# A change to a kernel

A Trainium2 kernel in raw Bass for eight cores. Each change is traced through the code before it is run; then its result is given, and at the end why.

## The inputs

From the reference program:

~~~python
D_MODEL = 1024
BATCH = 2
SEQ = 16384
DEPTH = 2
DEC_BATCH = 8
DEC_SEQ = 16
PAST_LEN = 1024
CHUNK = 64
WINDOW = 128
N_WIN_CHUNKS = WINDOW // CHUNK
HEAD_DIM = 64
N_Q_HEADS = 8
N_KV_HEADS = 2
GROUP = N_Q_HEADS // N_KV_HEADS
ATTN_WIDTH = N_Q_HEADS * HEAD_DIM
KV_WIDTH = N_KV_HEADS * HEAD_DIM
POOL_WINDOWS = (2, 4, 8, 16)
N_POOL_GROUPS = 4
POOL_WIDTH = 512
POOL_GROUP_DIM = POOL_WIDTH // N_POOL_GROUPS
POOL_MAXW = max(POOL_WINDOWS)
POOL_HIST = POOL_MAXW - 1
N_BRANCHES = 2
IN_WIDTH = ATTN_WIDTH + 2 * KV_WIDTH + POOL_WIDTH + N_BRANCHES * D_MODEL
D_FF = 2816
CONV_WIDTH = 3
CONV_HIST = CONV_WIDTH - 1
EPS = 1e-6
NEG_INF = -1e30
kernel_name = "hybrid_streaming_swa_pool_convffn_step"
def setup_inputs(seed: int = 0) -> dict:
    key = jax.random.key(seed)
    ks = jax.random.split(key, 24)
    def nrm(k, shape, scale):
        return jax.random.normal(k, shape, jnp.float32) * scale
    return {
        'x_prompt': nrm(ks[0], (BATCH, SEQ, D_MODEL), 1.0),
        'x_sample': nrm(ks[1], (DEC_BATCH, DEC_SEQ, D_MODEL), 1.0),
        'cache_k': nrm(ks[2], (DEPTH, DEC_BATCH, WINDOW, N_KV_HEADS, HEAD_DIM), 1.0),
        'cache_v': nrm(ks[3], (DEPTH, DEC_BATCH, WINDOW, N_KV_HEADS, HEAD_DIM), 1.0),
        'state_pool': nrm(ks[4], (DEPTH, DEC_BATCH, POOL_HIST, POOL_WIDTH), 1.0),
        'state_conv': nrm(ks[5], (DEPTH, DEC_BATCH, CONV_HIST, 2 * D_FF), 1.0),
        'norm_mix': 1.0 + nrm(ks[6], (DEPTH, D_MODEL), 0.05),
        'w_in': nrm(ks[7], (DEPTH, D_MODEL, IN_WIDTH), D_MODEL ** -0.5),
        'q_norm': 1.0 + nrm(ks[8], (DEPTH, HEAD_DIM), 0.05),
        'k_norm': 1.0 + nrm(ks[9], (DEPTH, HEAD_DIM), 0.05),
        'sinks': nrm(ks[10], (DEPTH, N_Q_HEADS), 1.0),
        'w_pool': nrm(ks[11], (DEPTH, N_POOL_GROUPS, POOL_GROUP_DIM, POOL_GROUP_DIM), POOL_GROUP_DIM ** -0.5),
        'pool_scale': 1.0 + nrm(ks[12], (DEPTH, POOL_WIDTH), 0.05),
        'w_br_attn': nrm(ks[13], (DEPTH, ATTN_WIDTH, D_MODEL), ATTN_WIDTH ** -0.5),
        'w_br_pool': nrm(ks[14], (DEPTH, POOL_WIDTH, D_MODEL), POOL_WIDTH ** -0.5),
        'gate_bias': nrm(ks[15], (DEPTH, N_BRANCHES, D_MODEL), 0.01),
        'w_out': nrm(ks[16], (DEPTH, D_MODEL, D_MODEL), D_MODEL ** -0.5),
        'norm_ffn': 1.0 + nrm(ks[17], (DEPTH, D_MODEL), 0.05),
        'w_up': nrm(ks[18], (DEPTH, D_MODEL, 2 * D_FF), D_MODEL ** -0.5),
        'conv_w': nrm(ks[19], (DEPTH, CONV_WIDTH, 2 * D_FF), CONV_WIDTH ** -0.5),
        'conv_b': nrm(ks[20], (DEPTH, 2 * D_FF), 0.01),
        'w_down': nrm(ks[21], (DEPTH, D_FF, D_MODEL), D_FF ** -0.5),
    }
~~~

## The kernel

This version passes the check below. Parts that the changes do not touch are left out, as marked.

~~~python
from contextlib import ExitStack
import numpy as np
import concourse.bass as bass
import concourse.mybir as mybir
from concourse.bass_utils import run_bass_kernel_spmd
F32 = mybir.dt.float32
BF16 = mybir.dt.bfloat16
ACTF = mybir.ActivationFunctionType
ALU = mybir.AluOpType
NCORES = 8
D = 1024
KT = 8
OWN = 4096
HALO = 384
TS = 16
TP = HALO + OWN
TT = TP + TS
EPS = 1e-6
DFF = 2816
NCH = 44
NJ = 22
PVL = 222
NXS = 4
NFG = 9
FW = 480
N0 = HALO + TS
NE = 194 + TS
MIX_UNITS = [("kv", 2048), ("q", 4096), ("pin", 4096), ("eg0", 4096), ("eg1", 4096), ("eg2", 4096), ("eg3", 4096),
             ("bra", 4096), ("brp", 4096), ("out0", 4096), ("out1", 4096)]
FFN_UNITS = [(f"up{f}", 4096) for f in range(11)] + [(f"dn{u}", 4096 if u < 5 else 2048) for u in range(6)]
UNITS = MIX_UNITS + FFN_UNITS
SIZE = dict(UNITS)
NU = len(UNITS)
UIDX = {n: i for i, (n, _) in enumerate(UNITS)}
OFF_G = [0, 8]
OFF_GB = 16
OFF_PS = 32
OFF_CW = [36, 80, 124]
OFF_CB = 168
OFF_GQ = 212
OFF_GK = 213
OFF_SK = 214
class Banks:
    def __init__(self, n=8):
        self.n = n
        self.clock = 0
        self.rel = {b: b - n for b in range(n)}
        self.busy = set()
        self.old = {}
    def get(self):
        b = min((b for b in range(self.n) if b not in self.busy), key=lambda x: self.rel[x])
        self.busy.add(b)
        return b
    def pair(self):
        c = [b for b in range(0, self.n, 2) if b not in self.busy and b + 1 not in self.busy]
        if not c:
            c = [b for b in range(self.n - 1) if b not in self.busy and b + 1 not in self.busy]
        b = min(c, key=lambda x: max(self.rel[x], self.rel[x + 1]))
        self.busy |= {b, b + 1}
        return b
    def put(self, *bs):
        for b in bs:
            self.clock += 1
            self.busy.discard(b)
            self.rel[b] = self.clock
# ... lines 66 to 71 left out
def mixer_groups(l):
# ... lines 73 to 82 left out
    g.f0 = None if l == 0 else 2
    gs.append(g)
    t = HALO if l == 0 else HALO + 128
    for i in range(1, 9):
# ... lines 87 to 93 left out
        t += g.N
        gs.append(g)
    assert t == TP
    return gs
def ffn_groups(l):
# ... lines 99 to 103 left out
    for i in range(NFG):
# ... lines 105 to 114 left out
        if g.samp:
            g.nsegs.append((g.n + 4, g.n + 4 + TS, TP))
            g.osegs.append((g.n + 2, g.n + 2 + TS, TP))
        g.zero = (g.n + 2, g.n + 4) if g.samp else None
        t += g.n
        gs.append(g)
    assert t == TP
    return gs
class Slots:
    def __init__(self):
        self.n = 0
        self.ends = {}
    def take(self, ended_by, slot=None):
        if slot is None:
            slot = self.n % NXS
            self.n += 1
        prev = self.ends.get(slot)
        self.ends[slot] = (f"xs{slot}", ended_by) if ended_by[0] == "st" else ("dve_xn", ended_by)
        return slot, prev
def order_of_work(mg, fg, nm):
    sl = Slots()
    out = []
    add = out.append
    ncast = [0]
    def cast():
        if ncast[0] < len(CASTS):
            add(("cast", ncast[0]))
            ncast[0] += 1
    def load(J, p, slot=None):
        J.slot[p], prev = sl.take((J.k, 2 * p + 1), slot)
        add(("load", J, p, prev))
    def rload(g, p, slot=None):
        g.slot[p], prev = sl.take(("st", g.k, p), slot)
        add(("rload", g, p, prev))
    def loads(J):
        for p in range(4):
            load(J, p)
    def scales(J):
        add(("root", J))
        for p in range(4):
            add(("scale", J, p))
    def projections(G, pooled=True):
        vs = [("v", G, t) for t in list(range(len(G.tiles))) + (["s"] if G.samp else [])]
        def p(j):
            return [("pin", G, j), ("win", G, j)] if pooled else []
        def d(j):
            return [("dT", G, j)] if pooled else []
        def q(c):
            return [("qk", G, c), ("sq", G, c)]
        return [q("k") + ([] if pooled else vs), p(3) + q(0) + [("rms", G, "k")], p(2) + q(1) + [("rms", G, 0)], p(1) + q(2) + [("rms", G, 1)] + d(3),
                q(3) + [("rms", G, 2)] + p(0), (vs[:2] if pooled else []) + [("rms", G, 3)] + (vs[2:] if pooled else []), d(2) + d(1) + d(0)
                + ([("pins", G)] if G.samp else []) + [("state", G)]]
    def att(G):
        n = len(G.att)
        steps = [[] for _ in range(2 * n + 1)]
        for a in range(n):
            steps[2 * a].append(("S", G, a))
            steps[2 * a + 1].append(("PV", G, a))
            steps[2 * a + 2].insert(0, ("T", G, a))
        return steps
    def att_close(*Gs):
        A = [(G, a) for G in Gs for a in range(len(G.att))]
        steps = []
        for i in range(len(A) + 2):
            steps.append(([("T",) + A[i - 2]] if 0 <= i - 2 < len(A) else []) + ([("PV",) + A[i - 1]] if 0 <= i - 1 < len(A) else [])
                         + ([("S",) + A[i]] if i < len(A) else []))
        return steps
    def mixer(l, i, steps):
        G, last = mg[l][i], i == 8
        job = nm[l, "f", 0] if last else nm[l, "m", i + 2] if 1 <= i <= 6 else None
        steps = list(steps)
        if last:
            for n in ("up0", "up1", "up2"):
                add(("wload", l, n))
        if job is not None:
            loads(job)
        for m in range(KT):
            add(("E", G, m))
            if steps:
                out.extend(steps.pop(0))
            if m in (1, 3, 5) and 1 <= i <= 7:
                cast()
            if job is not None:
                if 1 <= m <= 4:
                    add(("stat", job, m - 1))
                if m == 5:
                    add(("fold2", job))
                if m == 6:
                    add(("fold3", job))
            if last and m in (1, 3, 5):
                add(("wload", l, f"up{(m + 5) // 2}"))
                add(("wload", l, f"up{(m + 11) // 2}"))
        if last:
            add(("wload", l, "up9"))
            add(("wload", l, "up10"))
        if job is not None:
            scales(job)
        for p in range(4):
            rload(G, p)
        add(("F", G, 0, 0))
        while steps:
            out.extend(steps.pop(0))
        add(("F", G, 0, 1))
        for c in range(4):
            add(("Fx", G, c))
        add(("F", G, 1, 0))
        for c in range(4, 8):
            add(("Fx", G, c))
    def ffn_up(l, g, mid):
        for j in range(NJ):
            add(("up", g, j, 0))
            add(("up", g, j, 1))
            if j > 0:
                add(("gelu", g, j - 1))
            mid(j)
        add(("gelu", g, NJ - 1))
        if g.last or g.samp:
            add(("cstate", g))
    def ffn_down(l, g, job):
        add(("dn", g, 0, 0, 16))
        if job is not None:
            scales(job)
        for c in range(1, 4):
            add(("dn", g, c, 0, 16))
        for c in range(4):
            add(("dn", g, c, 16, NJ))
        for p in range(4):
            rload(g, p)
        for c in range(4):
            add(("dnx", g, c))
        for c in range(4, 8):
            add(("dn", g, c, 0, NJ))
        for c in range(4, 8):
            add(("dnx", g, c))
    def head():
        G0, G1, G2 = mg[0][0:3]
        n0, n1, n2 = (nm[0, "m", i] for i in range(3))
        for p in range(4):
            add(("x2k", n0, p))
        scales(n0)
        add(("xe", G0))
        for p in range(4):
            add(("x2k", n1, p))
        out.extend([("qk", G0, "k"), ("root", n1), ("sq", G0, "k"), ("scale", n1, 0)])
        out.extend([("v", G0, t) for t in (0, 1, 2, "s")])
        out.extend([("scale", n1, 1), ("scale", n1, 2), ("scale", n1, 3), ("rms", G0, "k")])
        for p in range(4):
            load(n2, p)
        for c in range(4):
            out.extend([("qk", G0, c), ("sq", G0, c)] + ([("rms", G0, c - 1)] if c else []))
        out.extend([("qk", G1, "k"), ("sq", G1, "k"), ("rms", G0, 3), ("v", G1, 0), ("v", G1, 1), ("rms", G1, "k"), ("v", G1, 2), ("v", G1, 3)])
        steps = att_close(G0)
        add(("wpt", 0))
        for c in range(4):
            out.extend([("qk", G1, c), ("sq", G1, c)] + ([("rms", G1, c - 1)] if c else []))
            out.extend(steps.pop(0))
            add(("stat", n2, c))
        for j in (3, 2, 1, 0):
            out.extend([("pin", G0, j), ("win", G0, j)])
            if j == 3:
                add(("rms", G1, 3))
        out.extend(steps.pop(0))
        add(("fold2", n2))
        steps = att_close(G1)
        for j in (3, 2, 1):
            out.extend([("pin", G1, j), ("win", G1, j)])
            out.extend(steps.pop(0))
            add(("dT", G0, j))
        add(("fold3", n2))
        scales(n2)
        add(("dT", G0, 0))
        out.extend([("qk", G2, "k"), ("sq", G2, "k"), ("dT", G1, 3)])
        out.extend([("v", G2, 0), ("v", G2, 1), ("rms", G2, "k"), ("v", G2, 2), ("v", G2, 3)])
        for c in range(4):
            out.extend([("qk", G2, c), ("sq", G2, c)] + ([("rms", G2, c - 1)] if c else []))
            if steps:
                out.extend(steps.pop(0))
            if c == 0:
                out.extend([("pin", G1, 0), ("win", G1, 0)])
            if c:
                add(("dT", G1, 3 - c))
        out.extend([("pins", G0), ("state", G0)])
        for j in (3, 2, 1):
            out.extend([("pin", G2, j), ("win", G2, j)])
            if j == 3:
                add(("rms", G2, 3))
        for f in range(4):
            add(("fold", 0, f))
        out.extend([("dT", G2, 3), ("pin", G2, 0), ("win", G2, 0)] + [("dT", G2, j) for j in (2, 1, 0)])
        return steps
    def change():
        g = fg[0][8]
        G0, G1, G2 = mg[1][0:3]
        n0, n1, n2 = (nm[1, "m", i] for i in range(3))
        def mid(j):
            if j == 0:
                loads(n1)
            if 1 <= j <= 4:
                add(("stat", n1, j - 1))
            if j == 6:
                add(("fold2", n1))
            if j == 7:
                add(("fold3", n1))
            if j == 8:
                scales(n1)
            if j == 10:
                loads(n0)
            if j in (11, 13, 15, 17):
                add(("stat", n0, (j - 11) // 2))
            if j == 18:
                add(("fold2", n0))
            if j == 19:
                add(("fold3", n0))
            if j in (3, 5, 7):
                add(("wload", 1, {3: "kv", 5: "q", 7: "pin"}[j]))
            if j == 13:
                add(("exp", 1))
        ffn_up(0, g, mid)
        add(("tables", 1))
        scales(n0)
        load(n2, 0, 4)
        load(n2, 1, 5)
        for p in projections(G1, False):
            out.extend(p)
        for c in range(4):
            add(("dn", g, c, 0, NJ))
        rload(g, 0, 0)
        rload(g, 1, 1)
        load(n2, 2, 2)
        load(n2, 3, 3)
        for c in range(4):
            add(("dnx", g, c))
        add(("xe", G0))
        for p in projections(G0):
            out.extend(p)
        for p in range(4):
            if p < 3:
                add(("pin", G1, 3 - p))
            add(("stat", n2, p))
        add(("wpt", 1))
        steps = att_close(G0, G1)
        for c in range(4, 8):
            add(("dn", g, c, 0, 11))
            out.extend(steps.pop(0))
            if c == 4:
                add(("fold2", n2))
            if c == 5:
                rload(g, 2, 0)
                rload(g, 3, 1)
            if c == 6:
                add(("fold3", n2))
                out.extend([("win", G1, 3), ("win", G1, 2), ("win", G1, 1)])
            add(("dn", g, c, 11, NJ))
        for c in range(4, 8):
            add(("dnx", g, c))
        scales(n2)
        for n in ("eg0", "brp", "bra", "eg1", "out0", "eg2", "eg3", "out1"):
            add(("wload", 1, n))
        add(("dT", G1, 3))
        *parts, rest = projections(G2)
        for p in parts:
            if p[0][0:2] == ("pin", G2):
                if p[0][2] == 3:
                    out.extend([("dT", G1, 2), ("pin", G1, 0), ("win", G1, 0)])
                if p[0][2] == 2:
                    add(("dT", G1, 1))
                if p[0][2] == 1:
                    add(("dT", G1, 0))
            out.extend(p)
            if steps:
                out.extend(steps.pop(0))
        while steps:
            out.extend(steps.pop(0))
        for f in range(4):
            add(("fold", 1, f))
        out.extend(rest)
    for l in range(2):
        begun = head() if l == 0 else []
        for i in range(9):
            steps = begun if i == 0 else att(mg[l][i + 1]) if i < 8 else []
            mixer(l, i, steps)
            if 1 <= i <= 6:
                for p in projections(mg[l][i + 2]):
                    out.extend(p)
        add(("corr", l))
        for g in fg[l]:
# ... lines 401 to 404 left out
            def mid(j):
# ... lines 406 to 409 left out
                if job is not None:
                    if j == 9:
                        loads(job)
                    if j in (11, 13, 15, 17):
                        add(("stat", job, (j - 11) // 2))
                    if j == 18:
                        add(("fold2", job))
                    if j == 20:
                        add(("fold3", job))
            ffn_up(l, g, mid)
            ffn_down(l, g, job)
    return out
CASTS = [(0, n) for n, _ in FFN_UNITS] + [(1, n) for n, _ in UNITS]
BASE = 16512
END = 229344
def build(marks, final):
    nc = bass.Bass("TRN2", target_bir_lowering=False)
    def din(name, shape, dt=F32):
        return nc.dram_tensor(name, list(shape), dt, kind="ExternalInput").ap()
    def dout(name, shape, dt=F32):
        return nc.dram_tensor(name, list(shape), dt, kind="ExternalOutput").ap()
    xT = din("xT", [KT, 128, TT])
    x0p = din("x0p", [4, 128, 2, N0])
    wun = din("wun", [2 * NU, 128, 4096])
    wpt_d = din("wpt", [2, 128, 512])
    pvec = din("pvec", [128, 2 * PVL])
    expA_d = din("expA", [128, 8, 128])
# ... lines 437 to 455 left out
    xm = [nc.dram_tensor(f"xm{l}", [KT, 128, TT], F32, kind="Internal").ap() for l in range(2)]
    x1 = nc.dram_tensor("x1", [KT, 128, TT], F32, kind="Internal").ap()
    wb = nc.dram_tensor("wb", [2 * NU, 128, 4096], BF16, kind="Internal").ap()
    with ExitStack() as es:
        off = {}
        def tile(name, shape, dt, at_):
            n = (int(np.prod(shape[1:])) * (4 if dt == F32 else 2) + 31) // 32 * 32
            off[name] = (at_, at_ + n)
            assert at_ + n <= END, name
            return nc.alloc_sbuf_tensor_at(name, list(shape), dt, offset=at_)
        top = [BASE]
        def sb(name, shape, dt):
            t = tile(name, shape, dt, top[0])
            top[0] = off[name][1]
            return t
# ... lines 471 to 491 left out
        def mixw(n):
            wt[n] = sb("w_" + n, [128, SIZE[n]], BF16)
        mixw("kv")
        mixw("q")
        mixw("pin")
        xn1 = sb("xn1", [128, KT, 512], BF16)
        dT1 = sb("dT1", [128, 4, 512], BF16)
        aT1 = sb("aT1", [128, 4, 512], BF16)
        expAB = [sb(f"exp{i}", [128, 8, 128], F32) for i in range(2)]
        PT = [sb(f"PT{i}", [128, 2, 1024], BF16) for i in range(2)]
        pinb = [sb(f"pinb{i}", [128, 528], F32) for i in range(3)]
        win = [sb(f"win{i}", [128, 528], F32) for i in range(2)]
        atok = [sb(f"atok{i}", [128, 512], BF16) for i in range(2)]
        kT = [sb(f"kT{i}", [128, 512], BF16) for i in range(2)]
        Vw = [sb(f"Vw{i}", [128, 4, 2, 66], BF16) for i in range(2)]
        wpt = sb("wpt_s", [128, 512], BF16)
        kcache = sb("kcache", [128, 128], BF16)
        Vcache = sb("Vcache", [128, 2, 66], BF16)
# ... lines 510 to 538 left out
        M = off["mixT"][0]
        onesf = tile("onesf", [128, 128], F32, off["aT0"][0])
        srt = [tile(f"srt{i}", [128, 512], F32, off[f"tg0{i}"][0]) for i in range(2)]
        sq = [tile(f"sq{i}", [128, 512], BF16, off[f"tg1{i}"][0]) for i in range(2)]
        wraw = tile("wraw", [128, 512], F32, off["atok0"][0])
        xst = [tile("xst0", [128, KT, N0], F32, M + 8192 - KT * N0 * 4), tile("xst1", [128, KT, 512], F32, off["w_out0"][0])]
# ... lines 545 to 559 left out
        psb = es.enter_context(nc.psum_tensor("psb", [128, 8, 512], F32))
        def pvc(l, o, n=1):
            return pv[:, l * PVL + o: l * PVL + o + n]
        def wv(n, k):
            return wt[n][:, 0:SIZE[n]].rearrange("p (k c) -> p k c", k=k)
        mg = [mixer_groups(l) for l in range(2)]
        fg = [ffn_groups(l) for l in range(2)]
        xn, aT, dT = [xn0, xn1], [aT0, aT1], [dT0, dT1]
        for l in range(2):
            for g in mg[l]:
# ... lines 570 to 573 left out
                g.off = g.qo = 0
                g.eA, g.eD, g.eM, g.q = aT[b], dT[b], mixT, qT
                if g.i == 0:
                    g.off = g.qo = g.C0
                    g.eX, g.eD, g.eM, g.q = xE, dE, mixE, qE
                    g.kx, g.vx = kg0, Vg0
                else:
                    g.kx, g.vx = kT[b], Vw[b]
                    if g.i == 1:
                        g.q = q1[l]
                g.att = []
                for t, c in enumerate(g.tiles):
                    q0 = max(g.C0 - c, 0)
                    if q0 >= 128 or (g.i == 0 and t == 0):
# ... lines 588 to 590 left out
                    else:
                        p = mg[l][g.i - 1]
                        kp, vp = p.kx[:, p.PE - 128:p.PE], p.vx[:, len(p.tiles) - 1]
                    g.att.append((c + q0, 128 - q0, q0, 128, kp, vp, g.kx[:, c:c + 128], g.vx[:, t]))
                if g.samp:
                    g.att.append((g.samp, TS, 0, TS, kcache[:, :], Vcache[:, :, :], kg0[:, g.samp:g.samp + TS], Vsam[:, :, :]))
            for g in fg[l]:
                g.slot = {}
        nm = {}
        for l in range(2):
            for g in mg[l]:
                J = nm[l, "m", g.i] = Norm()
# ... lines 603 to 605 left out
            for g in fg[l]:
                J = nm[l, "f", g.i] = Norm()
# ... lines 608 to 615 left out
        AG = order_of_work(mg, fg, nm)
        dram = {"xT": xT, "x1": x1, "xm0": xm[0], "xm1": xm[1]}
        def stored_by(src, t, n):
            if src == "xT":
                return []
            gs, segs = (mg[int(src[2])], "rsegs") if src[1] == "m" else (fg[0], "osegs")
            return [g for g in gs for (a, b, u) in (g.rsegs if segs == "rsegs" else g.osegs) if u < t + n and t < u + b - a]
        def rows(x, p, t, n):
            return x[2 * p:2 * p + 2, :, t:t + n].rearrange("k p t -> p k t")
        sems, value, bank = {}, {}, {}
        def sem(name):
            if name not in sems:
                sems[name] = es.enter_context(nc.semaphore(name))
            return sems[name]
        def up(name, key, n=1):
            value[name] = value.get(name, 0) + n
            marks[name, key] = value[name]
            return sem(name), n
        def at(name, key):
            assert not final or (name, key) in marks, (name, key)
            return sem(name), marks.get((name, key), 0)
        sq_turn = {it[1:]: i for i, it in enumerate([it for it in AG if it[0] == "sq"])}
        sq_at = list(sq_turn)
        pin_turn = {it[1:]: i for i, it in enumerate([it for it in AG if it[0] == "pin"])}
        pin_at = list(pin_turn)
        pb_at = [x for x in pin_at if x[0] is not mg[0][0]]
        pb_turn = {x: i for i, x in enumerate(pb_at)}
        def pin_tile(G, j):
            return pq0[:, j, :] if G is mg[0][0] else pinb[pb_turn[G, j] % 3]
        att_turn = {it[1:]: i for i, it in enumerate([it for it in AG if it[0] == "S"])}
        mix_turn = {it[1:]: i for i, it in enumerate([it for it in AG if it[0] == "E"])}
        mix_at = list(mix_turn)
        G0_, GL = mg[0][0], mg[0][8]
        def span_of(G, c):
            return 0 if c == "k" else G.C0
        def flat(G):
            return G.i < 3
        PB = Banks()
        def pe(e):
            def take(key, *ended):
                b = PB.get()
                bank[key] = b
                old = PB.old.get(b)
                PB.old[b] = ended
                return b, old
            def sum_squares(J, kk):
                e.wait_ge(*at("dve_x2" if J.keep == 0 and kk % 2 else "act_x2", (J.k, kk)))
                e.matmul(out=psb[:, bank["n", J.k], J.A:J.B], lhsT=onesf[:, :], rhs=sqx[kk % 3][:, J.A:J.B],
                         start=kk == 0, stop=kk == 7).then_inc(*up("pe_x2", (J.k, kk)))
            e.wait_ge(*at("dve_const", 0))
            for it in AG:
# ... lines 667 to 676 left out
                elif k == "root" and G.keep is None:
# ... lines 678 to 681 left out
                    e.matmul(out=psb[:, b, G.A:G.B], lhsT=ones[:, :], rhs=nhl[:, 0, G.A:G.B],
                             start=True, stop=True).then_inc(*up("pe_norm", G.k))
                elif k == "scale" and it[2] == 3:
                    PB.put(bank["n", G.k])
                elif k == "qk":
                    c = it[2]
                    n = "kv" if c == "k" else "q"
                    w, col, a = wv(n, 8), 0 if c == "k" else 128 * c, span_of(G, c)
                    b, old = take(("qk", G.k, c), "dve_qk", (G.k, c))
                    if old:
                        e.wait_ge(*at(*old))
# ... lines 693 to 699 left out
                    X, O = (G.X, 0) if c == "k" else (G.eX, G.off)
# ... lines 701 to 708 left out
                    if c == "k" and G is G0_:
                        sum_squares(mg[0][1].J, KT - 1)
                elif k == "rms":
                    c = it[2]
                    a, s = span_of(G, c), sq_turn[G, c] % 2
                    b, old = take(("rms", G.k, c), "act_ln", (G.k, c))
                    if old:
                        e.wait_ge(*at(*old))
                    e.wait_ge(*at("act_sq", (G.k, c)))
                    e.matmul(out=psb[:, b, a:G.N], lhsT=bones[:, :], rhs=sq[s][:, a:G.N],
                             start=True, stop=True).then_inc(*up("pe_rms", (G.k, c)))
                    PB.put(b)
                    PB.put(bank["qk", G.k, c])
                elif k == "v":
                    t = it[2]
# ... lines 724 to 732 left out
                    PB.put(b)
                elif k == "pin":
                    j = it[2]
                    a = 0 if G.own else G.C0 - 16
                    w = wv("pin", 8)
                    name = "dve_dT" if not flat(G) else "act_pinS" if G.samp else "act_pin"
                    b, old = take(("pin", G.k, j), name, (G.k, j))
                    if old:
                        e.wait_ge(*at(*old))
# ... lines 742 to 750 left out
                    if flat(G):
                        PB.put(b)
                elif k == "dT":
                    if not flat(G):
                        PB.put(bank["pin", G.k, it[2]])
                elif k == "S":
                    a = it[2]
                    col, n, q0, nkc, kp, vp, kc, vc = G.att[a]
                    if a == 0:
                        e.wait_ge(*at("dve_qk", (G.k, 3)))
                    if nkc == TS:
                        e.wait_ge(*at("kcache", G.l))
                    for X, (kx, nk) in enumerate(((kp, 128), (kc, nkc))):
                        b = PB.pair()
                        bank["s", G.k, a, X] = b
# ... lines 766 to 774 left out
                        PB.put(b, b + 1)
                elif k == "PV":
                    a = it[2]
                    col, n, q0, nkc, kp, vp, kc, vc = G.att[a]
                    pi = att_turn[G, a] % 2
                    b = PB.pair()
# ... lines 781 to 785 left out
                    if a == 0:
                        e.wait_ge(*at("dve_v", (G.k, "s" if G.samp else len(G.tiles) - 1)))
                        if G.i < 2:
                            e.wait_ge(*at("pool_ones", G.l))
# ... lines 790 to 800 left out
                elif k == "T":
                    a = it[2]
                    n, pi = G.att[a][1], att_turn[G, a] % 2
                    b, old = take(("t", G.k, a), "dve_aT", (G.k, a))
                    if old:
# ... lines 806 to 814 left out
                elif k == "fold":
# ... lines 816 to 820 left out
                    for h in range(2):
                        b, old = take(("fo", l, f, h), "dve_br" if h else "act_br", (l, f))
                        if old:
                            e.wait_ge(*at(*old))
                        e.matmul(out=psb[:, b, :], lhsT=wpt[:, f * 128:(f + 1) * 128], rhs=br[:, f, h * 512:(h + 1) * 512],
                                 start=True, stop=True).then_inc(*up("pe_fold", (l, f, h)))
                        PB.put(b)
                elif k == "E":
# ... lines 829 to 836 left out
                    for a in range(2):
                        b, old = take(("g", G.k, m, a), "act_tanh", (G.k, m, a))
                        bg.append(b)
                        if old:
                            e.wait_ge(*at(*old))
# ... lines 842 to 846 left out
                    for a in (1, 0):
                        b, old = take(("y", G.k, m, a), "dve_mix" if a else "dve_y0", (G.k, m))
                        bg.append(b)
                        if old:
                            e.wait_ge(*at(*old))
# ... lines 852 to 858 left out
                        if m == 0 and a == 0:
                            e.wait_ge(*at("dve_aT", (G.k, len(G.att) - 1)))
                            if G.i == 0:
                                e.wait_ge(*at(f"w{G.l}_bra", G.l))
# ... lines 863 to 925 left out
        def act(e):
# ... lines 927 to 933 left out
            for it in AG:
                k, G = it[0], it[1]
                if k == "x2k":
# ... lines 937 to 945 left out
                    before = ("pe_x2", (J.k, 7))
                elif k == "stat":
                    J, p = it[1:]
                    s = J.slot[p]
# ... lines 950 to 955 left out
                    for h in range(2):
# ... lines 957 to 960 left out
                        e.activation(out=sqx[b][:, J.A:J.B], in_=xs[s][:, h, J.A:J.B],
                                     func=ACTF.Square).then_inc(*up("act_x2", (J.k, kk)))
                elif k == "fold2":
                    e.wait_ge(*at(f"{G.adds}_x2s", (G.k, 7)))
                    for h in range(2):
                        e.activation(out=sqx[1][64 - h * 64:128 - h * 64, G.A:G.B], in_=sqx[0][h * 64:64 + h * 64, G.A:G.B],
                                     func=ACTF.Copy).then_inc(*up("act_fold", (G.k, h)))
                elif k == "fold3":
                    e.wait_ge(*at(f"{G.adds}_hl", (G.k, "sub")))
                    e.activation(out=nhl[0:64, 0, G.A:G.B], in_=nhl[0:64, 1, G.A:G.B],
                                 func=ACTF.Copy).then_inc(*up("act_hl", G.k))
                elif k == "root":
# ... lines 973 to 975 left out
                    else:
                        e.wait_ge(*at("pe_x2", (G.k, 7)))
                    e.activation(out=o, in_=o, func=ACTF.Ln, bias=epst[:, 0:1], scale=1.0).then_inc(*up("act_nl", G.k))
                    e.wait_ge(*at("act_nl", G.k))
                    e.activation(out=o, in_=o, func=ACTF.Exp, scale=-0.5).then_inc(*up("act_root", G.k))
                elif k == "sq":
                    c = it[2]
                    a, n = span_of(G, c), sq_turn[G, c]
# ... lines 984 to 990 left out
                    e.wait_ge(*at("pe_qk", (G.k, c)))
                    e.activation(out=sq[n % 2][:, a:G.N], in_=psb[:, bank["qk", G.k, c], a:G.N],
                                 func=ACTF.Square).then_inc(*up("act_sq", (G.k, c)))
                elif k == "rms":
                    c = it[2]
                    a, n = span_of(G, c), sq_turn[G, c]
# ... lines 997 to 999 left out
                    r = srt[n % 2][:, a:G.N]
                    e.activation(out=r, in_=psb[:, bank["rms", G.k, c], a:G.N], func=ACTF.Ln, bias=epst[:, 0:1],
                                 scale=1.0).then_inc(*up("act_ln", (G.k, c)))
                    e.wait_ge(*at("act_ln", (G.k, c)))
                    e.activation(out=r, in_=r, func=ACTF.Exp, scale=-0.5).then_inc(*up("act_rt", (G.k, c)))
                elif k == "pin":
                    j = it[2]
                    pb, b = pin_tile(G, j), bank["pin", G.k, j]
                    if pb_turn.get((G, j), 0) >= 3:
                        P, pj = pb_at[pb_turn[G, j] - 3]
# ... lines 1010 to 1014 left out
                    else:
# ... lines 1016 to 1019 left out
                        e.activation(out=pS0[:, j, 16:32], in_=psb[:, b, G.samp:G.samp + TS],
                                     func=ACTF.Copy).then_inc(*up("act_pinS", (G.k, j)))
                elif k == "wpt" and G == 0:
                    for l in range(2):
                        e.wait_ge(*at("c_pv", l))
                        e.activation(out=esink[:, l * 8:(l + 1) * 8], in_=pvc(l, OFF_SK, 8), func=ACTF.Exp).then_inc(*up("act_sink", l))
                elif k == "S":
                    a = it[2]
                    n, nkc = G.att[a][1], G.att[a][3]
                    for X, nk in ((0, 128), (1, nkc)):
                        b = bank["s", G.k, a, X]
                        o = psb[0:nk, b:b + 2, 0:4 * n]
                        e.wait_ge(*at("pe_s", (G.k, a, X)))
                        e.activation(out=o, in_=o, func=ACTF.Exp, scale=0.125).then_inc(*up("act_exp", (G.k, a, X)))
                elif k == "fold":
                    l, f = it[1:]
# ... lines 1036 to 1038 left out
                elif k == "E":
# ... lines 1040 to 1048 left out
                    for a in range(2):
                        e.wait_ge(*at("pe_gate", (G.k, m, a)))
                        c = G.l * 16 + a * 8 + m
                        e.activation(out=tg[a][n % 2][:, G.C0:G.N], in_=psb[:, bank["g", G.k, m, a], G.C0:G.N], func=ACTF.Tanh,
                                     bias=hgb[:, c:c + 1], scale=0.5).then_inc(*up("act_tanh", (G.k, m, a)))
                elif k == "up":
                    j, h = it[2:]
# ... lines 1056 to 1061 left out
                    e.activation(out=(uv if h else ug)[n % 3][:, 0:G.NN], in_=psb[:, b, 2:G.NP], func=ACTF.Identity,
                                 bias=pvc(G.l, OFF_CB + c), scale=pvc(G.l, OFF_CW[2] + c)).then_inc(*up("act_ev", (G.k, j, h)))
                    if G.last or G.samp:
                        if j == 0 and h == 0 and G.l == 1:
# ... lines 1066 to 1075 left out
                elif k == "wload":
# ... lines 1077 to 1087 left out
                    elif n == "dn0":
                        e.wait_ge(*at("pe_out", (mg[l][8].k, 7)))
                    elif n in ("kv", "q", "pin"):
                        e.wait_ge(*at("pe_up", ("0f8", {"kv": 1, "q": 3, "pin": 5}[n], 1)))
                    elif n == "eg0":
                        e.wait_ge(*at("dve_xn", (mg[1][2].k, 3)))
# ... lines 1094 to 1103 left out
        norm_before = {}
        js = [it[1] for it in AG if it[0] == "fold2"]
        for a, b in zip(js, js[1:]):
            norm_before[b] = a
        def add_squares(e, J, p):
            for h in range(2):
                kk = 2 * p + h
                if kk == 0:
                    continue
                e.wait_ge(*at("act_x2", (J.k, kk)))
                if kk > 1:
                    e.wait_ge(*at(f"{J.adds}_x2s", (J.k, kk - 1)))
                e.tensor_tensor(out=sqx[0][:, J.A:J.B], in0=sqx[0][:, J.A:J.B], in1=sqx[1 + kk % 2][:, J.A:J.B],
                                op=ALU.add).then_inc(*up(f"{J.adds}_x2s", (J.k, kk)))
        def halves_of_sum(e, J):
            A, B = J.A, J.B
            e.wait_ge(*at("act_fold", (J.k, 1)))
            e.tensor_tensor(out=sqx[0][:, A:B], in0=sqx[0][:, A:B], in1=sqx[1][:, A:B],
                            op=ALU.add).then_inc(*up(f"{J.adds}_hl", (J.k, "sum")))
            if J in norm_before:
                e.wait_ge(*at("pe_norm", norm_before[J].k))
            e.wait_ge(*at(f"{J.adds}_hl", (J.k, "sum")))
            e.tensor_copy(out=nhl[:, 1, A:B], in_=sqx[0][:, A:B]).then_inc(*up(f"{J.adds}_hl", (J.k, "high")))
            e.wait_ge(*at(f"{J.adds}_hl", (J.k, "high")))
            e.tensor_tensor(out=nhl[:, 0, A:B], in0=sqx[0][:, A:B], in1=nhl[:, 1, A:B],
                            op=ALU.subtract).then_inc(*up(f"{J.adds}_hl", (J.k, "sub")))
        def dve(e):
# ... lines 1131 to 1138 left out
            for it in AG:
                k, G = it[0], it[1]
                if k == "x2k" and G.keep == 0:
# ... lines 1142 to 1147 left out
                    e.tensor_tensor(out=sqx[kk % 3][:, J.A:J.B], in0=x, in1=x, op=ALU.mult).then_inc(*up("dve_x2", (J.k, kk)))
                elif k == "scale":
                    J, p = it[1:]
                    if p == 0:
# ... lines 1152 to 1160 left out
                    for h in range(2):
                        kk = 2 * p + h
                        e.scalar_tensor_tensor(out=J.dst[:, kk, J.A:J.B], in0=X[:, o + h, J.A:J.B], scalar=pvc(J.l, OFF_G[J.ni] + kk),
                                               in1=psb[:, bank["n", J.k], J.A:J.B], op0=ALU.mult, op1=ALU.mult).then_inc(
                            *up("dve_xn", (J.k, kk)))
                elif k == "stat" and G.adds == "dve":
                    add_squares(e, G, it[2])
                elif k == "fold2" and G.adds == "dve":
                    halves_of_sum(e, G)
                elif k == "xe":
                    e.wait_ge(*at("dve_xn", (G.k, 7)))
                    e.tensor_copy(out=xE[:, :, 0:G.N - G.C0], in_=G.X[:, :, G.C0:G.N]).then_inc(*up("dve_xe", G.k))
                elif k == "rms":
                    c = it[2]
                    r, b = srt[sq_turn[G, c] % 2], bank["qk", G.k, c]
                    if c == "k" and G.i >= 3:
                        P = mg[G.l][G.i - 1]
                        e.wait_ge(*at("pe_s", (P.k, len(P.att) - 1, 1)))
                    if c == "k" and G.l == 1 and (G.samp or G.last):
                        e.wait_ge(*at("st_kn" if G.samp else "st_kp", 0))
                    e.wait_ge(*at("act_rt", (G.k, c)))
                    to = []
                    if c == "k" and G.samp:
                        to.append((G.samp, G.N, kn32s[:, :]))
                    if c == "k" and G.last:
                        to.append((384, 512, kn32p[:, :]))
                    to.append((0, G.N, G.kx[:, 0:G.N]) if c == "k" else (G.C0, G.N, G.q[:, c, G.C0 - G.qo:G.N - G.qo]))
                    for (lo, hi, dst) in to:
                        ins = e.scalar_tensor_tensor(out=dst, in0=psb[:, b, lo:hi], scalar=pvc(G.l, OFF_GK if c == "k" else OFF_GQ),
                                                     in1=r[:, lo:hi], op0=ALU.mult, op1=ALU.mult)
                    ins.then_inc(*up("dve_qk", (G.k, c)))
                elif k == "v":
# ... lines 1193 to 1195 left out
                    if t == 0 and G.i >= 3:
                        P = mg[G.l][G.i - 1]
                        e.wait_ge(*at("pe_pv", (P.k, len(P.att) - 1)))
                    if t == "s" or (G.last and t == 3):
                        if (G.l, t) != (0, "s"):
# ... lines 1201 to 1205 left out
                    e.tensor_copy(out=dst, in_=src.rearrange("p (g d) -> p g d", g=2)).then_inc(*up("dve_v", (G.k, t)))
                elif k == "dT":
                    j = it[2]
                    n = G.N if G.own else G.PE - G.C0
                    pb, cur = pin_tile(G, j), win[win_last[G, j]]
                    src = pb[:, 16:16 + n] if flat(G) else psb[:, bank["pin", G.k, j], 0:n]
                    o = G.eD[:, j, G.C0 - G.off:G.PE - G.off]
                    e.wait_ge(*at("pool_win", (G.k, j, j)))
# ... lines 1214 to 1226 left out
                elif k == "pins":
# ... lines 1228 to 1244 left out
                    ins.then_inc(*up("dve_pins", G.k))
                elif k == "wpt":
                    l = it[1]
                    e.wait_ge(*at("c_wpt", l))
                    for g in range(4):
                        ins = e.tensor_scalar(out=wpt[:, g * 128:(g + 1) * 128], in0=wraw[:, g * 128:(g + 1) * 128],
                                              scalar1=pvc(l, OFF_PS + g), scalar2=None, op0=ALU.mult)
                    ins.then_inc(*up("dve_wpt", l))
# ... lines 1253 to 1258 left out
                elif k == "S":
                    a = it[2]
                    col, n, q0, nkc = G.att[a][0:4]
                    pi = att_turn[G, a] % 2
                    if a == 0 and G.i < 2:
# ... lines 1264 to 1272 left out
                elif k == "PV":
                    a = it[2]
                    n, pi, b = G.att[a][1], att_turn[G, a] % 2, bank["pv", G.k, a]
                    O = psb[0:n, b:b + 2, 0:260].rearrange("p g (h e) -> p g h e", h=4)
                    if a == 0 and G.l == 0 and G.i == 0:
# ... lines 1278 to 1288 left out
                elif k == "T":
                    a = it[2]
                    col, n = G.att[a][0:2]
                    o = psb[:, bank["t", G.k, a], :].bitcast(BF16).rearrange("p (k t) -> p k t", k=8)
                    e.wait_ge(*at("pe_t", (G.k, a)))
# ... lines 1294 to 1341 left out
                elif k == "dnx":
# ... lines 1343 to 1349 left out
                    if G.samp:
                        cuts.append((G.n + 2, G.NN))
                    if h == 0:
                        e.wait_ge(*at(f"xs{s}", ("rl", G.k, p)))
# ... lines 1354 to 1363 left out
        for (G, j) in pin_at:
            win_first[G, j] = 1 - z
            z = win_last[G, j] = (1 - z + j) % 2
        def first_load(e, n, parts=1):
            h = SIZE[n] // parts
            for i in range(parts):
                e.dma_start(out=wt[n][:, i * h:(i + 1) * h], in_=wun[UIDX[n], :, i * h:(i + 1) * h]).then_inc(*up(f"w0_{n}_{'ab'[i]}" if parts > 1 else "w0_" + n, 0, 16))
        def pool(e):
# ... lines 1372 to 1384 left out
            e.wait_ge(*at("xs0", ("ld", mg[0][2].k, 0)))
            first_load(e, "pin", 2)
            for n in ("brp", "eg0", "bra", "eg1", "eg2", "eg3"):
                first_load(e, n)
            e.wait_ge(*at("dve_xn", (mg[0][1].k, 7)))
            first_load(e, "out0")
            for it in AG:
                k, G = it[0], it[1]
                if k == "load" and G.zero is not None:
# ... lines 1394 to 1396 left out
                    e.memset(xs[J.slot[p]][:, :, J.zero[0]:J.zero[1]], 0.0).then_inc(*up("pool_zero", (J.k, p)))
                elif k == "stat" and G.adds == "pool":
                    add_squares(e, G, it[2])
                elif k == "fold2" and G.adds == "pool":
                    halves_of_sum(e, G)
                elif k == "win":
# ... lines 1403 to 1405 left out
                    if G.own:
                        P = mg[G.l][G.i - 1]
# ... lines 1408 to 1415 left out
                    for s in range(j + 1):
# ... lines 1417 to 1426 left out
                        if s > 0:
                            e.wait_ge(*at("pool_win", (G.k, j, s - 1)))
                        e.tensor_tensor(out=win[z][:, lo:16 + n], in0=cur[:, lo:16 + n], in1=cur[:, lo - d:16 + n - d],
                                        op=ALU.add).then_inc(*up("pool_win", (G.k, j, s)))
                        cur, z = win[z], 1 - z
                    if G.l == 1 and G.i == 0 and j == 3:
                        e.wait_ge(*at("st_ph", 0))
                    e.tensor_copy(out=phist[:, j, :], in_=pb[:, n:n + 16]).then_inc(*up("pool_ph", (G.k, j)))
                elif k == "E" and G.l == 0 and G.i == 0 and it[2] == 0:
                    e.wait_ge(*at("pe_s", (mg[0][1].k, len(mg[0][1].att) - 1, 1)))
                    e.wait_ge(*at("dve_dT", (G.k, 0)))
                    first_load(e, "out1")
# ... lines 1439 to 1482 left out
        def sp(e):
# ... lines 1484 to 1496 left out
            for it in AG:
                k, G = it[0], it[1]
                if k == "load":
                    J, p, prev = it[1:]
                    s = J.slot[p]
                    if J.k == "0m2" and p == 0:
                        e.wait_ge(*at("w0_q_a", 0))
                        for i, d in enumerate((expA_d, expB_d)):
                            e.dma_start(out=expAB[i][:], in_=d).then_inc(*up(f"exp{i}", 0, 16))
                    if prev:
# ... lines 1507 to 1575 left out
                elif k == "exp":
                    e.wait_ge(*at("pe_up", ("0f8", 11, 1)))
                    for i, d in enumerate((expA_d, expB_d)):
                        e.dma_start(out=expAB[i][:], in_=d).then_inc(*up(f"exp{i}", 1, 16))
                elif k == "tables":
# ... lines 1581 to 1591 left out
def build_nc():
    marks = {}
    build(marks, False)
    return build(marks, True)
def _fm(a, k):
    C = a.shape[1]
    return np.ascontiguousarray(a.reshape(k, 128, C).transpose(1, 0, 2)).reshape(128, k * C)
def _pack_units(w_in, w_br_attn, w_br_pool, w_out, w_up, w_down):
    out = np.zeros((2 * NU, 128, 4096), np.float32)
    def put(l, n, a):
        out[l * NU + UIDX[n], :, 0:a.shape[1]] = a
    for l in range(2):
# ... lines 1604 to 1606 left out
        put(l, "q", _fm(q, 8))
        put(l, "pin", _fm(wi[:, 768:1280], 8))
        for mp in range(4):
            g0 = wi[:, 1280 + mp * 256: 1280 + (mp + 1) * 256]
# ... lines 1611 to 1640 left out
def _const_tables():
# ... lines 1642 to 1652 left out
    t = np.arange(16)
    for g, w in enumerate((2, 4, 8, 16)):
        inv_any[:, g, :] = 1.0 / w
        inv_first[:, g, :] = 1.0 / np.minimum(t + 1, w)
    return expA, expB, ident, inv_any, inv_first
_NC_CACHE = {}
def kernel(x_prompt, x_sample, cache_k, cache_v, state_pool, state_conv,
# ... lines 1660 to 1663 left out
    wun = _pack_units(f(w_in), f(w_br_attn), f(w_br_pool), f(w_out), f(w_up), f(w_down))
    wpt = np.ascontiguousarray(f(w_pool).transpose(0, 3, 1, 2)).reshape(2, 128, 512)
    pvt = _pack_vec(f(norm_mix), f(norm_ffn), f(gate_bias), f(pool_scale), f(conv_w), f(conv_b), f(q_norm), f(k_norm), f(sinks))
    expA, expB, ident, inv_any, inv_first = _const_tables()
    B = x_prompt.shape[0]
    in_maps = []
    for c in range(NCORES):
# ... lines 1671 to 1678 left out
        sph[:, :, :, 1:16] = state_pool[:, c].reshape(2, 15, 4, 128).transpose(0, 3, 2, 1)
        in_maps.append({
            "xT": xT.reshape(KT, 128, TT), "wun": wun, "wpt": wpt, "pvec": pvt, "expA": expA, "expB": expB,
            "invc": inv_first if qt == 0 else inv_any, "ident": ident,
            "x0p": np.ascontiguousarray(np.concatenate([xT[:, 0:HALO], xT[:, TP:]], 1).reshape(4, 2, 128, HALO + TS).transpose(0, 2, 1, 3)),
# ... lines 1684 to 1693 left out
    R = res.results
    y_prompt = np.zeros((B, 4 * OWN, D), np.float32)
    y_sample = []
    for c in range(NCORES):
        b, qt = c // 4, c % 4
        y = R[c]["yT"].reshape(D, OWN + TS)
        y_prompt[b, qt * OWN:(qt + 1) * OWN] = y[:, 0:OWN].T
        y_sample.append(y[:, OWN:].T)
    y_sample = np.stack(y_sample, 0)
    def kfix(a):
        return np.ascontiguousarray(a.transpose(0, 2, 1)).reshape(2, a.shape[2], 2, 64)
    def pfix(a):
        return np.ascontiguousarray(a[:, :, :, 1:16].transpose(0, 3, 2, 1)).reshape(2, 15, 512)
    def cfix(a):
        return np.ascontiguousarray(a.transpose(0, 3, 2, 1)).reshape(2, 2, NCH * 128)
# ... lines 1709 to 1721 left out
~~~

## The check

Each version is built for the chip and then run in the instruction-level simulator with its race detector on. The run must end, and the outputs must be finite and agree with the reference within bounds. A version can fail by a data race, a semaphore race, a deadlock, NaN or inf, wrong values, a read of memory that it has not written, or a refusal by the build. The simulator fills memory that was never written with NaN and refuses most reads of bytes that still belong to an earlier tile.

## Change 1, to the kernel above

~~~diff
--- before.py
+++ after.py
@@ -179,6 +179,14 @@
             steps.append(([("T",) + A[i - 2]] if 0 <= i - 2 < len(A) else []) + ([("PV",) + A[i - 1]] if 0 <= i - 1 < len(A) else [])
                          + ([("S",) + A[i]] if i < len(A) else []))
         return steps
+    def att_wide(*Gs):
+        A = [(G, a) for G in Gs for a in range(len(G.att))]
+        steps = [[] for _ in range(2 * len(A) + 2)]
+        for i, t in enumerate(A):
+            steps[2 * i].append(("S",) + t)
+            steps[2 * i + 2].insert(0, ("PV",) + t)
+            steps[2 * i + 3].append(("T",) + t)
+        return steps
     def mixer(l, i, steps):
         G, last = mg[l][i], i == 8
         job = nm[l, "f", 0] if last else nm[l, "m", i + 2] if 1 <= i <= 6 else None
@@ -257,50 +265,49 @@
             add(("x2k", n1, p))
         out.extend([("qk", G0, "k"), ("root", n1), ("sq", G0, "k"), ("scale", n1, 0)])
         out.extend([("v", G0, t) for t in (0, 1, 2, "s")])
-        out.extend([("scale", n1, 1), ("scale", n1, 2), ("scale", n1, 3), ("rms", G0, "k")])
+        out.extend([("scale", n1, 1), ("scale", n1, 2), ("rms", G0, "k")])
         for p in range(4):
             load(n2, p)
         for c in range(4):
             out.extend([("qk", G0, c), ("sq", G0, c)] + ([("rms", G0, c - 1)] if c else []))
-        out.extend([("qk", G1, "k"), ("sq", G1, "k"), ("rms", G0, 3), ("v", G1, 0), ("v", G1, 1), ("rms", G1, "k"), ("v", G1, 2), ("v", G1, 3)])
-        steps = att_close(G0)
-        add(("wpt", 0))
-        for c in range(4):
-            out.extend([("qk", G1, c), ("sq", G1, c)] + ([("rms", G1, c - 1)] if c else []))
-            out.extend(steps.pop(0))
-            add(("stat", n2, c))
-        for j in (3, 2, 1, 0):
-            out.extend([("pin", G0, j), ("win", G0, j)])
-            if j == 3:
-                add(("rms", G1, 3))
-        out.extend(steps.pop(0))
-        add(("fold2", n2))
-        steps = att_close(G1)
-        for j in (3, 2, 1):
-            out.extend([("pin", G1, j), ("win", G1, j)])
-            out.extend(steps.pop(0))
-            add(("dT", G0, j))
-        add(("fold3", n2))
-        scales(n2)
-        add(("dT", G0, 0))
-        out.extend([("qk", G2, "k"), ("sq", G2, "k"), ("dT", G1, 3)])
-        out.extend([("v", G2, 0), ("v", G2, 1), ("rms", G2, "k"), ("v", G2, 2), ("v", G2, 3)])
-        for c in range(4):
-            out.extend([("qk", G2, c), ("sq", G2, c)] + ([("rms", G2, c - 1)] if c else []))
+        out.extend([("scale", n1, 3), ("qk", G1, "k"), ("sq", G1, "k"), ("rms", G0, 3), ("v", G1, 0), ("v", G1, 1), ("rms", G1, "k"),
+                    ("v", G1, 2), ("v", G1, 3), ("wpt", 0)])
+        steps = att_wide(G0, G1)
+        def piece(*stages):
+            out.extend(stages)
             if steps:
                 out.extend(steps.pop(0))
+        piece(("qk", G1, 0), ("sq", G1, 0))
+        for c in range(1, 4):
+            piece(("qk", G1, c), ("sq", G1, c), ("rms", G1, c - 1), ("stat", n2, c - 1))
+        add(("stat", n2, 3))
+        piece(("pin", G0, 3), ("rms", G1, 3), ("pin", G0, 2), ("fold2", n2), ("win", G0, 3))
+        piece(("pin", G0, 1), ("pin", G0, 0), ("dT", G0, 3), ("win", G0, 2), ("win", G0, 1), ("win", G0, 0))
+        for j in (3, 2, 1):
+            if j == 2:
+                add(("fold3", n2))
+            piece(("pin", G1, j), ("win", G1, j))
+            if j > 1:
+                add(("dT", G0, j - 1))
+        add(("dT", G0, 0))
+        scales(n2)
+        piece(("qk", G2, "k"), ("sq", G2, "k"))
+        piece(("v", G2, 0), ("v", G2, 1), ("rms", G2, "k"), ("v", G2, 2), ("v", G2, 3), ("dT", G1, 3))
+        for c in range(4):
+            piece(("qk", G2, c), ("sq", G2, c), *([("rms", G2, c - 1)] if c else []))
             if c == 0:
                 out.extend([("pin", G1, 0), ("win", G1, 0)])
             if c:
                 add(("dT", G1, 3 - c))
         out.extend([("pins", G0), ("state", G0)])
         for j in (3, 2, 1):
-            out.extend([("pin", G2, j), ("win", G2, j)])
-            if j == 3:
-                add(("rms", G2, 3))
+            piece(("pin", G2, j), ("win", G2, j), *([("rms", G2, 3)] if j == 3 else []))
         for f in range(4):
             add(("fold", 0, f))
-        out.extend([("dT", G2, 3), ("pin", G2, 0), ("win", G2, 0)] + [("dT", G2, j) for j in (2, 1, 0)])
+        out.extend([("dT", G2, 3), ("pin", G2, 0), ("win", G2, 0)])
+        steps += [[]] * (3 - len(steps))
+        for j in (2, 1, 0):
+            steps[2 - j] = steps[2 - j] + [("dT", G2, j)]
         return steps
     def change():
         g = fg[0][8]
~~~

### Trace

1. Diff, hunk by hunk.
 - Hunk 1 adds `att_wide`: a new order of S, PV and T (PSUM pairs, `PT`, `atok`, `aT`).
 - Hunk 2a moves `("scale", n1, 3)` from before `("rms", G0, "k")` to after G0's four query projections (bank `n` of n1, `xst1`, `xn1`).
 - Hunk 2b merges the G0 and G1 attention into one `att_wide(G0, G1)`, drained by `piece`.
 - Hunk 2c groups G0's pins before its wins, and moves `dT` G0, `stat`, `fold2`, `fold3` and `scales(n2)` (`pq0`, `win`, `sqx`, `nhl`, `xn0`).
 - Hunk 2d spreads pieces over the G2 projections and moves `dT` G2 2, 1, 0 into the returned list, which `mixer(0, 0)` interleaves with `E`.

2. Counts. NE = 210 gives G0's C0 = 190, so its tile 0 is dropped; tiles 1 and 2 plus the sample make 3 entries, as the old five-step `att_close(G0)` confirms. G1 has 4 tiles. So A has 7 entries and `steps` has 16 lists. For i = 0: S at 0, PV at 2, T at 3. For i = 3 (first of G1): 6, 8, 9. For i = 6: 12, 14, 15, which is the last index, so nothing overruns.

3. Is every list drained? The pieces pop: G1 qk 0 takes 0; c = 1..3 take 1, 2, 3; the two G0 pin pieces take 4 and 5; G1 pins 3, 2, 1 take 6, 7, 8; qk G2 k takes 9; v G2 takes 10; c = 0..3 take 11 to 14; pin G2 3 takes 15. Pins 2 and 1 find `steps` empty and are guarded by `if steps:`. Then `steps += [[]] * 3` yields three lists. They share one object, but `steps[2 - j] + [...]` makes new lists. All 7 T stages precede the first `E`.

4. Are the operands of each S, PV and T produced earlier? S(G0,0) is in list 0, after `("rms", G0, 3)`, so `dve_qk (G0, 3)` can be met. S(G1,0) is in list 6; `("rms", G1, 3)` is in the piece that pops list 4. v G0 and v G1 all precede. `wpt`, which also makes `esink` on act, precedes list 0, keeping `wraw` ahead of the `atok` it overlays.

5. Two-deep buffers. `pi = att_turn[...] % 2` follows the S order. PT: S_i rewrites the tile read by PV_{i-2}; PV_{i-2} is in list 2i-2, S_i in 2i. atok: PV_i rewrites what T_{i-2} reads; T_{i-2} is in list 2i-1, PV_i in 2i+2. In list 2i, PV_{i-1} stands before S_i. So no wait has to point to a later item. The exact PT wait line is left out; it was already needed for a two-deep ring.

6. PSUM banks. S does `PB.pair()` and `PB.put(b, b + 1)` inside its loop; a later taker waits on `old`. Holds across items are `qk` until `rms` and `n` until scale 3. With n1 held longer, the peak in G0's queries is n1, qk c, qk c-1 and a rms bank: four of eight. With attention pieces one qk is held (qk c until the next piece), which leaves pairs free. While `root` n2 to scale 3 runs, no qk is held. `Banks` cannot run dry.

7. Does the late `scale n1 3` deadlock? The pool prologue waits `dve_xn (n1, 7)` before `first_load(e, "out0")`, and its item loop starts after that. dve now reaches that scale behind v G0 and rms G0 k, 0, 1, 2. Those need pe and act work on G0, `w_q`, and `xE`; none is a pool loop item. The sp load of n2 waits `w0_q_a` only in the printed lines. The first pool loop work for n2 (`stat`, if n2's adds are on pool) comes after it. The prologue's beginning is left out, but it must load `w_q` ahead, since `first_load(e, "pin", 2)` already waits on a load that waits on `w0_q_a`. No cycle.

8. Does the late scale leave `xst1` exposed? `xst1` sits at `w_out0` and spans 16384 bytes, so if `w_out1` follows `w_out0`, chunks 4 to 7 lie in it. Pool writes out0 only after `dve_xn (n1, 7)`. The out1 load waits `pe_s` of G1's last entry and `dve_dT (G0, 0)`, which suggests that `q1[0]` and `pq0` share that space; their placement is left out. Even so, the act pin G0 write follows pe's pin G0, queued after qk G1, which needs the finished `xn1`; the rms G1 0 write follows through `act_rt`. Ordered by semaphores.

9. pin rings. `pb_turn`: G1 3, 2, 1, 0 are 0..3, G2 3, 2, 1, 0 are 4..7. Pin G1 0 (turn 3) needs dT G1 3, placed in the v G2 piece, before it. Pin G2 3 needs dT G1 2 (c = 1); pin G2 2 needs dT G1 1 (c = 2); pin G2 1 needs dT G1 0 (c = 3); pin G2 0 needs dT G2 3, directly before it. All are met.

10. win rings. `win_first` and `win_last` come from `pin_at`, still 3, 2, 1, 0 for G0, G1, G2, and the win order matches. Can pool and dve lock? Win G1 3 can need dT G0 1 and 0, which dve reaches after G1's early pieces. Between lie S, PV, T and dT G0 2 and 1, which need only wins of G0. No item there needs win G1 3. The pool reuse waits themselves are left out.

11. n2 norm. Stats 0 to 2 go with c = 1..3, stat 3 next, then `fold2` ahead of win G0 3 on pool; `fold3` stands at j = 2, after it. `act_fold` needs only the completed sums. n2 is the first `fold2`, so `norm_before` adds no wait. `scales(n2)` rewrites `xn0` after all of qk, v and pin G0; the order of these readers is unchanged, so a wait keyed on the last pin retains its meaning.

12. Moved dT G2. Win G2 0 on pool might wait for dT G2 1, now after E G0 1 on dve. E G0 1 uses weights from pool's prologue; pool's out1 load, behind win G2 0, serves F, which comes after all eight E. dT G2 0 follows E G0 2 and needs win G2 0. No cycle. `dE` and G2's `dT0` cannot overlap in the old code either, since dT G2 then stood in the list ahead of E G0, which reads `dE`.

13. Earlier pins. Pin G0 3 now precedes S(G0,2), and dT G0 3 precedes PV(G0,2). Would `pq0` or `dE` cover a G0 attention buffer? The overlay lines are left out; the printed out1 guard fits `pq0` lying in weight space. `aT0` carries `onesf`, whose last read is in qk G0 k, before T(G0,0) on pe. `q1` and `qT` being separate matters since rms G2 0 now precedes S(G1,3); the code names them separately and the `pe_s` guard on out1 places `q1[0]` away from `qT`.

14. Weighing. No printed line fails. The riskiest new access is rms G2 0 writing `qT` before S(G1,3) has read its queries; `g.q = q1[l]` closes it. The next is the delayed `xst1` read, closed by qk G1's wait for the finished `xn1`, which the later writers follow by semaphores as in step 8. The remaining doubt is in unseen overlays. The forecast is a pass.

Verdict before the run: it passes the check (chance of passing: 80 in 100).

### Result

The version passed the check.

## Why change 1 passed

A near version deadlocked:

~~~text
DeadlockException: Deadlock detected!
simulate(): machine quiescent with 5 timeline(s) still parked — deadlock:
  Core 0: PL waits for DVE, DVE waits for ACT, ACT waits for PL.
  Core 0: PL is stuck at I-35027 (EventSemaphore, just before kernel.py:1435): dve_dT (Sem140) is 0 and must be >= 1. DVE I-28276 (TensorScalarPtr, kernel.py:1230) would add 1, but comes 5 instructions after I-28271, where DVE is stuck; 71 more instructions would add to it.
[cut]
~~~

From that version to this one:

~~~diff
--- before.py
+++ after.py
@@ -281,12 +281,13 @@
         for c in range(1, 4):
             piece(("qk", G1, c), ("sq", G1, c), ("rms", G1, c - 1), ("stat", n2, c - 1))
-        piece(("pin", G0, 3), ("win", G0, 3), ("rms", G1, 3), ("pin", G0, 2), ("win", G0, 2), ("stat", n2, 3))
-        piece(("pin", G0, 1), ("win", G0, 1), ("pin", G0, 0), ("win", G0, 0))
-        add(("fold2", n2))
+        add(("stat", n2, 3))
+        piece(("pin", G0, 3), ("rms", G1, 3), ("pin", G0, 2), ("fold2", n2), ("win", G0, 3))
+        piece(("pin", G0, 1), ("pin", G0, 0), ("dT", G0, 3), ("win", G0, 2), ("win", G0, 1), ("win", G0, 0))
         for j in (3, 2, 1):
-            if j == 1:
+            if j == 2:
                 add(("fold3", n2))
             piece(("pin", G1, j), ("win", G1, j))
-            add(("dT", G0, j))
+            if j > 1:
+                add(("dT", G0, j - 1))
         add(("dT", G0, 0))
         scales(n2)
~~~

The easiest break is a three-engine cycle. In the win ring, `win_first[G, j] = 1 - z` and `win_last[G, j] = (1 - z + j) % 2` give this: with z before j = 3, the four adds end in buffer z. The second add of win G0 2 overwrites z, so Pool needs dT G0 3 first.

The near version queued win G0 2 on Pool ahead of `("stat", n2, 3)`, and put dT G0 3 on DVE after `piece(("pin", G1, 3), ("win", G1, 3))`. That piece pops list 6, which holds PV(G0,2) and S(G1,0). ACT meets `fold2` first and waits for the sums of stat 3, which lie behind Pool's block (the line that sets n2's `adds` is left out; the message's ACT waiting for PL places them on Pool). DVE, just short of dT G0 3, waits for ACT, likely for the exp of S(G1,0). The message's `dve_dT` at 0, needing 1, fits: dT G0 3 is the first.

Here `add(("stat", n2, 3))` and `("fold2", n2)` precede win G0 3, and dT G0 3 precedes win G0 2 and list 6. Pool has then finished everything that ACT's fold2 and fold3 wait for, so Pool's later waits on dT G0 2, 1 and 0 cannot close the cycle. The rule comes from the code: each engine takes items in list order, so an item may not wait on one that depends on something behind it in its own engine's queue.

On a chip. No chip run of this version is shown, and a pass in the simulator leaves that open.

The trace in hindsight. The forecast was right. Step 1 is inexact at "groups G0's pins before its wins": win G0 3 still precedes pins G0 1 and 0. Step 11 came nearest: it places stat 3 and fold2 ahead of win G0 3, but does not connect that to deadlock.

Step 10 is false at "which need only wins of G0": S on DVE also needs ACT's exp, and ACT's queue passes fold2 and fold3, which wait on Pool's sums. Its pair, win G1 3 on dT G0 1 and 0, is real; the tighter pair, win G0 2 on dT G0 3, was not examined.

Step 12 checked win G2 0 against dT G2 1, but by the printed formulas the first writes one buffer and the second reads the other. The pair that shares a buffer is win G2 1, whose second add overwrites the tile that dT G2 2 reads; that dT now follows E G0 0, and no cycle results.

Steps 8 and 13 rested on left-out overlays; the pass settles them for the simulator only.

To carry over. When stages are reordered in one list that several in-order engines follow, trace each two-buffer reuse wait through every engine queue, including work of another job, such as a norm, queued behind the blocked item.
